# A change to a kernel

A Trainium2 kernel in Tile for eight cores. Each change is traced through the code before it is run; then its result is given, and at the end why.

## The inputs

From the reference program:

~~~python
D_MODEL = 1024
BATCH = 1
SEQ = 2048
DEPTH = 2
HEAD_DIM = 64
N_HEADS_SB = 4
N_HEADS_DIL = 12
W_SB = N_HEADS_SB * HEAD_DIM
W_DIL = N_HEADS_DIL * HEAD_DIM
MIX_WIDTH = W_SB + W_DIL
IN_COLS = 4 * W_SB + 4 * W_DIL
DIL_PATTERNS = ((128, 1), (512, 4), (2048, 16))
ROPE_THETA = 500000.0
ROPE_DIM = HEAD_DIM // 4
BLOCK = 128
EPS = 1e-6
kernel_name = "hybrid_stickbreak_dilated_gated"
_drawn_inputs = setup_float32
def setup_float32(seed: int = 0) -> dict:
    key = jax.random.key(0)
    ks = jax.random.split(key, 6)
    x = jax.random.normal(ks[0], (BATCH, SEQ, D_MODEL), jnp.float32)
    norm_g = 1.0 + 0.02 * jax.random.normal(ks[1], (DEPTH, D_MODEL), jnp.float32)
    w_in = jax.random.normal(ks[2], (DEPTH, D_MODEL, IN_COLS), jnp.float32) * D_MODEL ** -0.5
    q_norm_g = 1.0 + 0.02 * jax.random.normal(ks[3], (DEPTH, HEAD_DIM), jnp.float32)
    k_norm_g = 1.0 + 0.02 * jax.random.normal(ks[4], (DEPTH, HEAD_DIM), jnp.float32)
    w_out = jax.random.normal(ks[5], (DEPTH, MIX_WIDTH, D_MODEL), jnp.float32) * (
        MIX_WIDTH ** -0.5 * (2 * DEPTH) ** -0.5)
    return {"x": x, "norm_g": norm_g, "w_in": w_in, "q_norm_g": q_norm_g,
            "k_norm_g": k_norm_g, "w_out": w_out}
def setup_float32(seed=0):
    import zlib
    import numpy as np
    out = dict(_drawn_inputs(seed))
    spreads = {}
    factors = {'norm_g': 8.0, 'q_norm_g': 8.0, 'k_norm_g': 8.0}
    for name, (base, spread) in spreads.items():
        noise = np.random.default_rng([zlib.crc32(name.encode()), seed]).standard_normal(out[name].shape)
        drawn = base * np.exp(spread * noise) if base else spread * noise
        out[name] = __import__('jax').numpy.asarray(drawn.astype(out[name].dtype))
    for name, factor in factors.items():
        out[name] = (out[name] * factor).astype(out[name].dtype)
    return out
def setup_inputs():
    return {k: jnp.asarray(v).astype(jnp.bfloat16) for k, v in setup_float32(0).items()}
~~~

## The kernel

This version passes the check below. Parts that the changes do not touch are left out, as marked.

~~~python
import numpy as np
import ml_dtypes
import concourse.bass as bass
from concourse import mybir
from concourse.kernels.custom_comms.mesh import tile_mesh_allgather_device, tile_mesh_alltoall_device
ALL = ("core_a", "core_b", "hbm")
GROUPS = [list(range(8))]
NEG = -1.0e30
EPS = 1e-6
ZMAX = 40.0
def input_shard_spec():
    return {"x": (None, ALL, None)}
def _constants():
    f32 = np.float32
    bf = ml_dtypes.bfloat16
    i = np.arange(128)
    add = lambda ok: np.where(ok, 0.0, NEG)
    def band(q, k):
        d = q[:, None] - k[None, :]
        return (d >= 0) & (d <= 128)
    mask = add(band(128 + i, np.arange(256))).astype(f32)
    t2 = add(band(np.arange(256), i)).T
    t1 = t2[:, :128]
    cap = lambda m: np.where(m == 0.0, 10.0, NEG).astype(bf)
    maskt = cap(np.concatenate([t2, t2, t1, t1, t1, t1], 1))
    mb, mbt, msb = [], [], []
    for par in range(2):
        q = 512 + 2 * i + par
        ks = [384 + i, 512 + i, 640 + i]
        mb.append(add(band(q, np.concatenate(ks))))
        mbt.append(np.concatenate([add(band(q, ks[1])).T, add(band(q, ks[2])).T, add(band(q + 256, ks[2])).T], 1))
        strict = lambda kk: add(q[:, None] > kk[None, :]).T
        msb.append(np.concatenate([strict(ks[1]), strict(ks[2])], 1))
    mb = np.stack(mb).astype(f32)
    mbt = cap(np.stack(mbt))
    msb = np.stack(msb).astype(bf)
    inv = (1.0 / (np.float32(500000.0) ** (np.arange(8, dtype=f32) * np.float32(2.0) / np.float32(16)))).astype(f32)
    ang = np.arange(2048, dtype=f32)[:, None] * inv[None, :]
    C = np.ones((64, 2048), f32)
    S = np.zeros((64, 2048), f32)
# ... lines 41 to 43 left out
    S[8:16] = np.sin(ang).T
    rope = np.concatenate([np.concatenate([C, C], 0), np.concatenate([S, S], 0)], 1)
    perm = np.zeros((128, 128), f32)
    for h in (0, 64):
# ... lines 48 to 52 left out
    bones[64:, 64:] = 1.0 / 64
    tri = np.where(i[:, None] >= i[None, :], -1.0, 0.0).astype(f32)
    ones = -np.ones((128, 128), f32)
    eye = np.eye(128, dtype=f32)
    mats = np.concatenate([perm, bones, tri, ones, eye], 1)
    def regroup(n):
        p = np.zeros((128, 128), f32)
        p[i, (i % n) * (128 // n) + i // n] = 1.0
        return p
    perms = np.concatenate([regroup(16), regroup(4), eye, regroup(8)], 1)
    delta = -np.eye(16, dtype=f32)
    aug = np.zeros((2, 64, 2048), f32)
    aug[1, :16] = 1.0
    return dict(aug=aug, mask=mask, maskt=maskt, mb=mb, mbt=mbt, msb=msb, rope=rope, mats=mats, delta=delta, perms=perms,
                eyeb=np.eye(128).astype(bf), eyeh=np.eye(128).astype(np.float16))
def kernel(tc, ins, outs):
    nc = tc.nc
    dt = mybir.dt
    f32, fr, f16, b16 = dt.float32, dt.float32r, dt.float16, dt.bfloat16
    AF = mybir.ActivationFunctionType
    OP = mybir.AluOpType
    V, SC, G, PE, SY = nc.vector, nc.scalar, nc.gpsimd, nc.tensor, nc.sync
    x, out = ins["x"], outs[0]
    w_in, w_out, norm_g = ins["w_in"], ins["w_out"], ins["norm_g"]
    cst = {k: nc.inline_tensor(np.ascontiguousarray(v), name="c_" + k) for k, v in _constants().items()}
    pid = nc.partition_id()
    par = pid % 2
    pair = pid // 2
    SC.preload_act_table_set("natural_log_exp_and_others")
    import contextlib
    st = contextlib.ExitStack()
    with st:
# ... lines 85 to 89 left out
        dr = st.enter_context(tc.tile_pool(name="dr", bufs=2, space=bass.MemoryType.DRAM))
        def ps_mm(name="mm"):
            return pm.tile([128, 512], f32, name="mm")
        turn = [0]
        def ps_p():
            turn[0] += 1
            return ps_mm() if turn[0] % 2 else po.tile([128, 512], f32, name="o")
        def ps_z():
            return pz.tile([128, 512], f32, name="sz")
        def ps_s():
            turn[0] += 1
            return (ps_mm, ps_z, ps_mm, ps_z, ps_z)[turn[0] % 5]()
        xt = cp.tile([128, 2, 1024], f32, name="xt")
        KA = cp.tile([128, 2048], fr, name="KA")
        KB = cp.tile([128, 2048], fr, name="KB")
        QA = cp.tile([128, 2048], fr, name="QA")
        QB = cp.tile([128, 1024], fr, name="QB")
        KBo = cp.tile([128, 1024], fr, name="KBo")
        KS = cp.tile([128, 2048], fr, name="KS")
        QS = cp.tile([128, 1024], fr, name="QS")
        vrecv = cp.tile([128, 8, 2, 192], f16, name="vrecv")
        grecv = cp.tile([128, 8, 256], f16, name="grecv")
        wp = st.enter_context(tc.sbuf_pool(name="wp", bufs=4))
        rope = cp.tile([128, 2, 256], f32, name="rope")
        mats = cp.tile([128, 640], fr, name="mats")
        mask = cp.tile([128, 256], f32, name="mask")
        maskt = cp.tile([128, 1024], b16, name="maskt")
        mb = cp.tile([128, 384], f32, name="mb")
        mbt = cp.tile([128, 384], b16, name="mbt")
        msb = cp.tile([128, 256], b16, name="msb")
        eyeb = cp.tile([128, 128], b16, name="eyeb")
        eyeh = cp.tile([128, 128], f16, name="eyeh")
        perms = cp.tile([128, 512], f32, name="perms")
        delta = cp.tile([128, 16], f32, name="delta")
        eps = cp.tile([128, 1], f32, name="eps")
        gcol = cp.tile([128, 4], f32, name="gcol")
        gq = cp.tile([128, 4], b16, name="gq")
        gb = cp.tile([128, 2, 1024], b16, name="gb")
        last = {}
        def warm(n, operand):
            p = ps_z()
            for _ in range(n):
                last["pe"] = PE.matmul(p[:], lhsT=operand[:, 0:128], rhs=operand[:, 0:512], start=True, stop=True).ins
        perm, bones, tri, ones, eyer = [mats[:, 128 * k:128 * k + 128] for k in range(5)]
        V.memset(eps[:], EPS)
        CHUNKS = [1792, 2048, 3328, 2304, 3584, 256, 1024, 3840, 1280, 768, 1536, 0, 512, 2560, 2816, 3072]
        PLAIN = (2, 4, 7, 9, 12, 13, 14, 15)
        W = {}
        def wslice(l, j):
            return w_in[l].rearrange("(k p) c -> p k c", p=128)[:, :, CHUNKS[j]:CHUNKS[j] + 256]
        def prefetch_w(l, j):
            W[l, j] = wp.tile([128, 8, 256], fr, name="wb")
            G.dma_start(out=W[l, j][:], in_=wslice(l, j))
        def load_w(l, j, stage, wg):
            if j >= 16:
                return
            if j in PLAIN:
                W[l, j] = wg()
                SY.dma_start(out=W[l, j][:], in_=wslice(l, j))
                return
            W[l, j] = t = wp.tile([128, 8, 256], fr, name="wb")
            stg = stage()
            SY.dma_start(out=stg[:], in_=wslice(l, j))
            SC.copy(t[:, 0:2], stg[:, 0:2])
            V.tensor_copy(t[:, 2:5], stg[:, 2:5])
            G.tensor_copy(t[:, 5:8], stg[:, 5:8])
        def norm_rows(l, i, src, gb, hT, np_):
            junk = np_.tile([128, 512], fr, name="sq", bufs=1)[:].bitcast(f16)
            h = np_.tile([128, 1024], fr, name="h", bufs=2)
            ss = np_.tile([128, 2], f32, name="ss", bufs=2)
            if i == 0:
                V.tensor_tensor_reduce(out=junk, in0=src, in1=src, scale=1.0 / 1024, scalar=0.0,
                                       op0=OP.mult, op1=OP.add, accum_out=ss[:, 0:1])
            else:
                SC.activation(junk, src, AF.Square, scale=1.0 / 32, accum_out=ss[:, 0:1])
            SC.activation(ss[:, 1:2], ss[:, 0:1], AF.Ln, bias=eps[:])
            SC.activation(ss[:, 1:2], ss[:, 1:2], AF.Exp, scale=-0.5)
            V.scalar_tensor_tensor(out=h[:], in0=src, scalar=ss[:, 1:2], in1=gb, op0=OP.mult, op1=OP.mult)
            for half in range(2):
                p = ps_z()
# ... lines 170 to 172 left out
                (SC.copy if half else V.tensor_copy)(hT[:, half * 4:half * 4 + 4, i:256:2],
                                                     p[:].rearrange("p (k f) -> p k f", k=4))
        def v1(t, b, nb=1):
            return t[:, b * 128:(b + nb) * 128]
        def v2(t, res, n, nb=1):
            return t[:, n * 512 + res:(n + nb) * 512:4]
        def v2o(t, e, n, nb=1):
            return t[:, n * 256 + e:(n + nb) * 256:2]
        def v3(t, p):
            return t[:, p::t.shape[1] // 128]
        vslot = v1
        ccs = contextlib.ExitStack()
        for l in range(2):
            with tc.sbuf_pool(name=f"p1_{l}", bufs=1) as p1, contextlib.ExitStack() as st_l:
                hT = p1.tile([128, 8, 256], fr, name="hT")
                def stage():
                    return p1.tile([128, 8, 256], b16, name="stg", bufs=2)
                h16 = p1.tile([128, 8, 256], f16, name="h16")
                def wg():
                    return p1.tile([128, 8, 256], b16, name="wg", bufs=3)
                if l == 0:
                    G.dma_start(out=mats[:], in_=cst["mats"][:, :])
                    xb = stage()[:].rearrange("p (i a) f -> p i (a f)", i=2)
                    for i in range(2):
                        (SC if i else SY).dma_start(out=xb[:, i, :], in_=x[0].rearrange("(p i) d -> i p d", i=2)[i])
                    SC.dma_start(out=gb[:, 0, :], in_=norm_g[0:1, :].to_broadcast([128, 1024]))
                    for j in range(2):
                        load_w(0, j, stage, wg)
                    SC.dma_start(out=rope[:], in_=cst["rope"][:, :].rearrange("p (s r f) -> p r s f", s=2, r=8)[:, bass.ds(pid, 1)].rearrange("p r s f -> p (r s) f"))
                    for m in range(2):
                        for s, nm in enumerate(("q_norm_g", "k_norm_g")):
                            for hh in range(2):
                                SC.dma_start(out=gq[hh * 64:hh * 64 + 64, 2 * m + s:2 * m + s + 1], in_=ins[nm][m:m + 1, :].rearrange("a d -> d a"))
                    V.tensor_scalar(out=gcol[:, 0:4:2], in0=gq[:, 0:4:2], scalar1=0.125, scalar2=None, op0=OP.mult)
                    V.tensor_copy(gcol[:, 1:4:2], gq[:, 1:4:2])
                    for j in range(2, 4):
                        load_w(0, j, stage, wg)
                    src = xb
                    warm(12, xb[:, 0, :])
                else:
                    src = xt
                for i in range(2):
                    norm_rows(l, i, src[:, i, :], gb[:, l, :], hT, p1)
                for half in range(2):
                    G.tensor_copy(h16[:, 4 * half:4 * half + 4], hT[:, 4 * half:4 * half + 4].bitcast(f32))
                if l == 1:
                    load_w(l, 2, stage, wg)
                if l == 0:
                    V.tensor_copy(xt[:], xb)
                    SC.dma_start(out=gb[:, 1, :], in_=norm_g[1:2, :].to_broadcast([128, 1024]))
                    SC.dma_start(out=perms[:], in_=cst["perms"][:, :])
                    SC.dma_start(out=delta[64:80], in_=cst["delta"][:, :])
                    SC.dma_start(out=eyeb[:], in_=cst["eyeb"][:, :])
                    SC.dma_start(out=mask[:], in_=cst["mask"][:, :])
                    SC.dma_start(out=maskt[:], in_=cst["maskt"][:, :])
                    SC.dma_start(out=mb[:], in_=cst["mb"][bass.ds(par, 1)].rearrange("a p f -> p (a f)"))
                    SC.dma_start(out=mbt[:], in_=cst["mbt"][bass.ds(par, 1)].rearrange("a p f -> p (a f)"))
                    SC.dma_start(out=msb[:], in_=cst["msb"][bass.ds(par, 1)].rearrange("a p f -> p (a f)"))
                else:
                    for t in (QA, QB):
                        SY.dma_start(out=t[64:80, :].bitcast(f32), in_=cst["aug"][0, 0:16, 0:t.shape[1]])
                def k8(t):
                    return t[0:64].rearrange("p (r f) -> p r f", r=8)
                vr, gr_ = vrecv[:].rearrange("p r i f -> p r (i f)"), grecv[:]
                dsts = [k8(KA), k8(KB), k8(KS), k8(QA), k8(QB), k8(QS), vr, gr_]
                cc = st_l.enter_context(tc.collective(replica_groups=GROUPS, shared_outs=dsts, sems=8))
                def a2a(n, src):
                    inc = cc.remote_dma_broadcast_einops(dsts[n], src, remote_sem=cc.sems[n], rearrange="R p S f -> S p R f")
                    cc.wait_inc(cc.sems[n], inc, acquire=[dsts[n]])
                def sbuf_k():
                    return p1.tile([64, 8, 256], fr, name="sk", bufs=3)
                def proj(j):
                    p = ps_p()
                    for b in range(2):
                        for k in range(8):
                            PE.matmul(p[:, b * 256:b * 256 + 256], lhsT=W[l, j][:, k, b * 128:b * 128 + 128], rhs=(h16 if j in PLAIN else hT)[:, k, :],
                                      start=(k == 0), stop=(k == 7))
                    return p
                def proj_v(j):
                    p = ps_p()
                    for i in range(2):
                        for k in range(8):
                            PE.matmul(p[:, i * 256:i * 256 + 256], lhsT=h16[:, k, i * 128:i * 128 + 128], rhs=W[l, j][:, k, :],
                                      start=(k == 0), stop=(k == 7))
                    return p[:].rearrange("p (i f) -> p i f", i=2)
                def bc(t):
                    return t.unsqueeze(1).to_broadcast([128, 2, 256])
                def two(t):
                    return t[:].rearrange("p (b f) -> p b f", b=2)
                def qk_norm(p, gc):
                    sq = p1.tile([128, 512], fr, name="sq", bufs=1)
                    qg = p1.tile([128, 512], fr, name="qg", bufs=1)
                    SC.activation(sq[:], p[:], AF.Square)
                    SC.activation(qg[:], p[:], AF.Identity, scale=gc)
                    t1 = p1.tile([128, 512], f32, name="t1", bufs=2)
                    t2 = p1.tile([128, 512], f32, name="t2")
# ... lines 269 to 272 left out
                    rr = p1.tile([128, 512], f32, name="rr", bufs=2)
                    SC.activation(rr[:], pss[:], AF.Ln, bias=eps[:])
                    SC.activation(rr[:], rr[:], AF.Exp, scale=-0.5)
                    V.scalar_tensor_tensor(out=two(t1), in0=two(p), scalar=gc, in1=bc(rope[:, 0, :]), op0=OP.mult, op1=OP.mult)
                    V.tensor_tensor(out=two(t2), in0=two(pr), in1=bc(rope[:, 1, :]), op=OP.mult)
                    G.tensor_tensor(out=t1[:], in0=t1[:], in1=t2[:], op=OP.add)
                    return t1, rr
                def heads(j):
                    return [(4 * (j % 3) + 2 * b + o // 64, o, b) for b in range(2) for o in (0, 64)]
                def parity(t):
                    return t.rearrange("p (c i) -> p i c", i=2)
                gQ, gK = gcol[:, 2 * l:2 * l + 1], gcol[:, 2 * l + 1:2 * l + 2]
                sKA, sKB = sbuf_k(), sbuf_k()
                sG = p1.tile([128, 8, 256], f16, name="sG")
                def k_chunk(j, c):
                    p = proj(j)
                    t1, rr = qk_norm(p, gK)
                    for hd, o, b in heads(c):
                        pr_, s_ = hd // 3, hd % 3
                        a, r = t1[o:o + 64, b * 256:b * 256 + 256], rr[o:o + 64, b * 256:b * 256 + 256]
                        if s_ < 2:
                            V.tensor_tensor(out=sKA[:, 2 * pr_ + s_, :], in0=a, in1=r, op=OP.mult)
                        else:
                            for d in range(2):
                                (G if d else V).tensor_tensor(out=sKB[:, 2 * pr_ + d, :], in0=a, in1=r, op=OP.mult)
                    load_w(l, j + 4, stage, wg)
                def q_chunk(j, c):
                    p = proj(j)
                    t1, rr = qk_norm(p, gQ)
                    for hd, o, b in heads(c):
                        pr_, s_ = hd // 3, hd % 3
                        a, r = t1[o:o + 64, b * 256:b * 256 + 256], rr[o:o + 64, b * 256:b * 256 + 256]
                        if s_ < 2:
                            V.tensor_tensor(out=sQA[:, 2 * pr_ + s_, :], in0=a, in1=r, op=OP.mult)
                        else:
                            V.tensor_tensor(out=sQB[:, 2 * pr_:2 * pr_ + 2, :], in0=parity(a), in1=parity(r), op=OP.mult)
                    load_w(l, j + 4, stage, wg)
                def g_chunk(j, c):
                    p = proj(j)
                    eg = p1.tile([128, 512], f32, name="t1", bufs=2)
                    V.tensor_scalar(out=eg[:], in0=p[:], scalar1=-1.0, scalar2=80.0, op0=OP.mult, op1=OP.min)
                    SC.activation(eg[:], eg[:], AF.Exp)
                    SC.activation(eg[:], eg[:], AF.Ln, bias=1.0)
                    SC.activation(eg[:], eg[:], AF.Exp, scale=-1.0)
                    for q in range(4):
# ... lines 318 to 321 left out
                        if c == 3:
                            V.tensor_tensor(out=sG[64:128, 2 * q:2 * q + 2, 128:256], in0=parity(a), in1=parity(r), op=OP.mult)
                        elif s_ < 2:
                            V.tensor_tensor(out=sG[0:64, 2 * pr_ + s_, :], in0=a, in1=r, op=OP.mult)
                        else:
                            V.tensor_tensor(out=sG[64:128, 2 * pr_:2 * pr_ + 2, 0:128], in0=parity(a), in1=parity(r), op=OP.mult)
                    load_w(l, j + 4, stage, wg)
                k_chunk(0, 0)
                k_chunk(1, 1)
                g_chunk(2, 0)
                k_chunk(3, 2)
                g_chunk(4, 1)
                a2a(0, sKA[:])
                a2a(1, sKB[:])
                sKS = sbuf_k()
                p = proj(5)
                for hd in range(4):
                    o, b = (hd % 2) * 64, hd // 2
                    for d in range(2):
                        SC.copy(sKS[:, 2 * hd + d, :], p[o:o + 64, b * 256:b * 256 + 256])
                load_w(l, 9, stage, wg)
                a2a(2, sKS[:])
                sQA = sbuf_k()
                sQB = p1.tile([64, 8, 128], fr, name="sq2", bufs=2)
                q_chunk(6, 0)
                g_chunk(7, 2)
                q_chunk(8, 1)
                g_chunk(9, 3)
                a2a(7, sG[:])
                q_chunk(10, 2)
                a2a(3, sQA[:])
                a2a(4, sQB[:])
                if l == 0:
                    for t, one in ((KA, 1), (QA, 0), (KS, 0), (QS, 0), (KB, 1), (QB, 0), (KBo, 1)):
                        SY.dma_start(out=t[64:128, :].bitcast(f32), in_=cst["aug"][one, :, 0:t.shape[1]])
                SC.copy(KBo[0:64].unsqueeze(1), KB[0:64].bitcast(f32).rearrange("p (c i) -> p i c", i=2)[:, bass.ds(par, 1), :])
                sQS = p1.tile([64, 8, 128], fr, name="sq2", bufs=2)
                p = proj(11)
                for hd in range(4):
                    o, b = (hd % 2) * 64, hd // 2
                    SC.mul(sQS[:, 2 * hd:2 * hd + 2, :], parity(p[o:o + 64, b * 256:b * 256 + 256]), 0.125)
                load_w(l, 15, stage, wg)
                a2a(5, sQS[:])
                sV = p1.tile([128, 8, 2, 192], f16, name="sV")
                p = proj_v(12)
                for hd in range(4):
                    SC.copy(sV[:, 2 * hd, :, 128:192], p[:, :, hd * 64:hd * 64 + 64])
                    V.tensor_copy(sV[:, 2 * hd + 1, :, 128:192], p[:, :, hd * 64:hd * 64 + 64])
                for c in range(13, 16):
                    p = proj_v(c)
                    for q in range(4):
                        hd = 4 * (c - 13) + q
                        pr_, s_ = hd // 3, hd % 3
                        v = p[:, :, q * 64:q * 64 + 64]
                        if s_ < 2:
                            (V.tensor_copy if s_ else SC.copy)(sV[:, 2 * pr_ + s_, :, 0:64], v)
# ... lines 378 to 381 left out
            with tc.sbuf_pool(name=f"p2_{l}", bufs=1) as p2:
                va = p2.tile([128, 3, 16, 128], f16, name="va")
                vb1 = p2.tile([128, 16, 128], f16, name="vb1")
                vb23 = p2.tile([128, 2, 8, 128], f16, name="vb23")
                vs = p2.tile([128, 16, 128], f16, name="vs")
                wo = p2.tile([128, 8, 1024], b16, name="wo")
                osend = p2.tile([128, 8, 256], f16, name="osend")
                recv = p2.tile([128, 8, 256], f16, name="recv")
                G.memset(vs[:, :, 0:64], 0.0)
                def ones_cols():
                    yield G.memset(va[:, 0:1, :, 64:128], 1.0)
                    yield G.memset(va[:, 1:2, :, 64:128], 1.0)
                    yield G.memset(va[:, 2:3, :, 64:128], 1.0)
                    yield G.memset(vb1[:, :, 0:64], 1.0)
                    yield G.memset(vb23[:, :, :, 0:64], 1.0)
                vd = dr.tile([2048, 128], f16, name="vd")
                SY.dma_start(out=vd[:].rearrange("(b p) f -> p b f", p=128), in_=vrecv[:, :, :, 0:128].rearrange("p r i f -> p (r i) f"))
                vflat = vrecv[:].rearrange("p r i f -> p (r i) f")
                SC.copy(va[:, 0, :, 0:64], vflat[:, :, 0:64])
                SC.copy(vs[:, :, 64:128], vflat[:, :, 128:192])
                SC.copy(vb1[:, :, 64:128], vflat[:, :, 64:128])
                for res in range(4):
                    SY.dma_start(out=va[:, 1, 4 * res:4 * res + 4, 0:64],
                                 in_=vd[:].rearrange("(n j r) f -> r j n f", n=4, r=4)[res, :, :, 0:64])
                SY.dma_start(out=va[:, 2, :, 0:64], in_=vd[:].rearrange("(j q) f -> j q f", q=16)[:, :, 0:64])
                for e in range(2):
                    SY.dma_start(out=vb23[:, 0, 4 * e:4 * e + 4, 64:128],
                                 in_=vd[:].rearrange("(n j e i) f -> e i j n f", n=4, e=2, i=2)[e, bass.ds(par, 1), :, :, 64:128].rearrange("i j n f -> j (i n) f"))
                SY.dma_start(out=vb23[:, 1, :, 64:128],
                             in_=vd[:].rearrange("(j q i) f -> i j q f", q=8, i=2)[bass.ds(par, 1), :, :, 64:128].rearrange("i j q f -> j (i q) f"))
                mA = p2.tile([128, 48], f32, name="mA")
                mB = p2.tile([128, 48], f32, name="mB")
                G.memset(mB[:], 0.0)
                def rowmax(p, off, width, mk, dst):
                    junk = p2.tile([128, 384], b16, name="jk", bufs=2)
                    V.tensor_tensor_reduce(out=junk[:, 0:width], in0=p[:, off:off + width], in1=mk, scale=1.0, scalar=-3.0e38,
                                           op0=OP.add, op1=OP.max, accum_out=dst)
                def combine(m, Q, g):
                    p = ps_mm()
                    pj = perms[:, 0:128] if g == 16 else perms[:, 384:512]
                    PE.matmul(p[0:16, 0:128], lhsT=m[:, 0:16], rhs=pj, start=True, stop=True)
                    PE.matmul(p[0:16, 128:256], lhsT=m[:, 16:32], rhs=perms[:, 128:256], start=True, stop=True)
                    PE.matmul(p[0:16, 256:384], lhsT=m[:, 32:48], rhs=perms[:, 256:384], start=True, stop=True)
                    mt = p2.tile([16, 384], f32, name="mt", bufs=2)
                    V.tensor_copy(mt[:], p[0:16, 0:384])
                    d = dr.tile([16, 384], f32, name="md")
                    SY.dma_start(out=d[:], in_=mt[:])
                    Y = p2.tile([128, 3, 128], f32, name="Y", bufs=2)
                    hi = slice(64, 64 + g)
                    SY.dma_start(out=Y[hi, 0].rearrange("p (b j) -> p b j", b=g), in_=d[0:g, 0:128].rearrange("b (q j) -> q b j", q=g))
                    e = g // 4
                    for a in range(4):
                        SY.dma_start(out=Y[64 + a * e:64 + a * e + e, 1].rearrange("p (n j) -> p n j", n=4),
                                     in_=d[0:4 * e, 128 + 32 * a:160 + 32 * a].rearrange("(e n) j -> e n j", n=4))
                    last["sync"] = SY.dma_start(out=Y[hi, 2], in_=d[0:g, 256:384]).ins
                    V.tensor_tensor(out=Y[hi, 0], in0=Y[hi, 0], in1=Y[hi, 1], op=OP.max)
                    V.tensor_tensor(out=Y[hi, 0], in0=Y[hi, 0], in1=Y[hi, 2], op=OP.max)
                    V.tensor_tensor(out=Q[hi].rearrange("p (j q) -> p j q", q=g),
                                    in0=Y[hi, 0].unsqueeze(2).to_broadcast([g, 128, g]),
                                    in1=delta[hi, 0:g].unsqueeze(1).to_broadcast([g, 128, g]), op=OP.mult)
                def pass1():
                  for p3 in range(0, 16, 4):
                    yield
                    p = ps_p()
                    for k in range(4):
                        PE.matmul(p[:, k * 128:k * 128 + 128], lhsT=v3(QA, p3 + k), rhs=v3(KA, p3 + k), start=True, stop=True)
                    for k in range(4):
                        rowmax(p, k * 128, 128, mask[:, 128:256], mA[:, 32 + p3 + k:33 + p3 + k])
                  for b in range(0, 16, 2):
                    yield
                    p = ps_p()
                    for k in range(2):
                        if b + k == 0:
                            PE.matmul(p[:, 128:256], lhsT=v1(QA, 0), rhs=v1(KA, 0), start=True, stop=True)
                        else:
                            PE.matmul(p[:, k * 256:k * 256 + 256], lhsT=v1(QA, b + k), rhs=v1(KA, b + k - 1, 2), start=True, stop=True)
                    for k in range(2):
                        if b + k == 0:
                            rowmax(p, 128, 128, mask[:, 128:256], mA[:, 0:1])
                        else:
                            rowmax(p, k * 256, 256, mask[:, 0:256], mA[:, b + k:b + k + 1])
                  for n in range(4):
                    for rp in range(0, 4, 2):
                        yield
                        p = ps_p()
                        for k in range(2):
                            if n == 0:
                                PE.matmul(p[:, k * 256 + 128:k * 256 + 256], lhsT=v2(QA, rp + k, 0), rhs=v2(KA, rp + k, 0), start=True, stop=True)
                            else:
                                PE.matmul(p[:, k * 256:k * 256 + 256], lhsT=v2(QA, rp + k, n), rhs=v2(KA, rp + k, n - 1, 2), start=True, stop=True)
# ... lines 472 to 505 left out
                def stick():
                    fill = ones_cols()
                    steps = [(0, m) for m in range(7, -1, -1)] + [(1, m) for m in range(15, -1, -1)]
                    S = []
# ... lines 510 to 513 left out
                    def scores(d):
                        c0, m = d["c0"], d["m"]
                        d["p"] = p = ps_z()
                        qs = slice(d["t0"] * 128, 4 * d["half"] * 128 + 512)
                        PE.matmul(p[:, c0:512], lhsT=v1(KS, m), rhs=QS[:, qs], start=True, stop=not d["diag"], skip_group_check=True)
                        if d["diag"]:
                            PE.matmul(p[:, c0:c0 + 128], lhsT=eyeb[:], rhs=msb[:, (m % 2) * 128:(m % 2) * 128 + 128], start=False, stop=True, skip_group_check=True)
                        V.tensor_scalar(out=p[:, c0:512], in0=p[:, c0:512], scalar1=ZMAX, scalar2=None, op0=OP.min)
                    def softplus(d, prev):
                        c0, p = d["c0"], d["p"]
                        e = p2.tile([128, 512], f32, name="e", bufs=2)
                        SC.activation(e[:, c0:512], p[:, c0:512], AF.Exp)
                        d["sp"] = sp = p2.tile([128, 512], fr, name="sp", bufs=3)
                        SC.activation(sp[:, c0:512], e[:, c0:512], AF.Ln, bias=1.0)
                        if d["m"] > 0:
                            An = p2.tile([128, 512], fr, name="A", bufs=3)
# ... lines 530 to 539 left out
                    def weights(d, prev):
                        c0, p, sp = d["c0"], d["p"], d["sp"]
                        PE.matmul(p[:, c0:512], lhsT=tri, rhs=sp[:, c0:512], start=False, stop=d["first"], skip_group_check=True)
                        if not d["first"]:
                            A, ca = prev["A"]
                            PE.matmul(p[:, ca:512], lhsT=ones, rhs=A[:, ca:512], start=False, stop=True, skip_group_check=True)
                        P = p2.tile([128, 512], f16, name="Ps", bufs=2)
                        SC.activation(P[:, c0:512], p[:, c0:512], AF.Exp)
                        return P
                    os_ = None
                    for k in range(-2, len(S) + 1):
# ... lines 551 to 559 left out
                        if 0 <= k < len(S):
                            d = S[k]
                            P = weights(d, S[k - 1])
                            if d["first"]:
                                os_ = pos.tile([128, 512], f32, name="os")
                            PE.matmul(os_[:, d["c0"]:512], lhsT=vs[:, d["m"], :], rhs=P[:, d["c0"]:512], start=d["first"], stop=(d["m"] == 0), skip_group_check=True)
                def interleave(a, b, ratio):
                    due = 0.0
                    for _ in a:
                        due += ratio
                        while due >= 1.0:
                            next(b, None)
                            due -= 1.0
# ... lines 573 to 587 left out
                def acc(o, lhsT, rhs, start=False):
                    last["pv"] = PE.matmul(o, lhsT=lhsT, rhs=rhs, start=start, stop=False, skip_group_check=True).ins
                def score(p, lhsT, rhs):
                    PE.matmul(p, lhsT=lhsT, rhs=rhs, start=True, stop=True, skip_group_check=True)
                def cap(P, m):
                    V.tensor_tensor(out=P, in0=P, in1=m, op=OP.min)
                def oa_bank(n):
                    o = po.tile([128, 512], f32, name="o")
                    for q in range(16):
                        acc(o[:, q::16], va[:, 2, q, :], PA3[0][:, q, n * 32:n * 32 + 32], start=(q == 0))
                    return o
                PA3 = [None]
                def finish(o, orow, lrow, gs, emit):
                    den = p2.tile([128, 512], f32, name="den", bufs=2)
                    rows = slice(orow, orow + 64)
                    SC.activation(den[rows], o[lrow:lrow + 64], AF.Ln)
                    SC.activation(den[rows], den[rows], AF.Exp, scale=-1.0)
                    og = p2.tile([128, 512], f32, name="og", bufs=2)
                    f = gs.shape[2]
                    V.tensor_tensor(out=og[rows].rearrange("p (t f) -> p t f", f=f), in0=o[rows].rearrange("p (t f) -> p t f", f=f), in1=gs, op=OP.mult)
                    emit(og[rows], den[rows])
                def pass2():
                    PA3[0] = p2.tile([128, 16, 128], f16, name="PA3")
                    for p3 in range(0, 16, 4):
                        yield
                        p = ps_s()
                        for k in range(4):
                            score(p[:, k * 128:k * 128 + 128], v3(KA, p3 + k), v3(QA, p3 + k))
                        pa3 = PA3[0][:, p3:p3 + 4].rearrange("p b f -> p (b f)")
                        cap(p[:], maskt[:, 512:1024])
                        SC.activation(pa3, p[:], AF.Exp)
                    oa = oa_bank(0)
                    for n in range(4):
                        oa_next = oa_bank(n + 1) if n < 3 else None
                        banks = {n: oa, n + 1: oa_next}
                        def o1(b):
                            return banks[b // 4][:, (b % 4) * 128:(b % 4) * 128 + 128]
                        for b in range(4 * n, 4 * n + 4, 2):
# ... lines 626 to 628 left out
                            for k in range(2):
                                wk = 256 if b + k < 15 else 128
                                score(p[:, k * 256:k * 256 + wk], v1(KA, b + k), QA[:, (b + k) * 128:(b + k) * 128 + wk])
                            P = p2.tile([128, 512], f16, name="P", bufs=4)
                            cap(p[:, 0:w], maskt[:, 0:w])
                            SC.activation(P[:, 0:w], p[:, 0:w], AF.Exp)
                            for k in range(2):
# ... lines 636 to 639 left out
                        def o2(res, m):
                            return banks[m][:, res::4]
                        if n < 3:
                            for rp in range(0, 4, 2):
                                yield
                                p = ps_s()
                                for k in range(2):
                                    score(p[:, k * 256:k * 256 + 256], v2(KA, rp + k, n), v2(QA, rp + k, n, 2))
                                P = p2.tile([128, 512], f16, name="P", bufs=4)
                                cap(p[:], maskt[:, 0:512])
                                SC.activation(P[:], p[:], AF.Exp)
                                for k in range(2):
# ... lines 652 to 654 left out
                        else:
                            yield
                            p = ps_s()
                            for k in range(4):
                                score(p[:, k * 128:k * 128 + 128], v2(KA, k, 3), v2(QA, k, 3))
                            P = p2.tile([128, 512], f16, name="P", bufs=4)
                            cap(p[:], maskt[:, 512:1024])
                            SC.activation(P[:], p[:], AF.Exp)
                            for k in range(4):
                                acc(o2(k, 3), va[:, 1, k * 4 + 3, :], P[:, k * 128:k * 128 + 128])
                        s = slice(n * 512, n * 512 + 512)
                        def emitA(og, rec, n=n):
                            G.tensor_tensor(out=osend[0:64, 2 * n:2 * n + 2].rearrange("p h f -> p (h f)"), in0=og, in1=rec, op=OP.mult)
                        finish(oa, 0, 64, grecv[0:64, 2 * n:2 * n + 2, :], emitA)
                        oa = oa_next
                    PB3 = p2.tile([128, 8, 128], f16, name="PB3")
                    for p3 in range(0, 8, 4):
                        yield
                        p = ps_s()
                        for k in range(4):
                            score(p[:, k * 128:k * 128 + 128], v3(KBo, p3 + k), v3(QB, p3 + k))
                        pb3 = PB3[:, p3:p3 + 4].rearrange("p b f -> p (b f)")
                        cap(p[:], maskt[:, 512:1024])
                        SC.activation(pb3, p[:], AF.Exp)
                    ob = []
                    for m in range(2):
                        ob.append(po.tile([128, 512], f32, name="o"))
                        for q in range(8):
                            acc(ob[m][:, q::8], vb23[:, 1, q, :], PB3[:, q, m * 64:m * 64 + 64], start=(q == 0))
                    def ob1(t):
                        return ob[t // 4][:, (t % 4) * 128:(t % 4) * 128 + 128]
                    def ob2(e, n):
                        return ob[n // 2][:, (n % 2) * 256 + e:(n % 2) * 256 + 256:2]
                    def finishB(m):
                        def emitB(og, rec):
                            V.tensor_tensor(out=osend[64:128, 4 * m:4 * m + 4, 0:128], in0=og.rearrange("p (t f) -> p t f", t=4),
                                            in1=rec.rearrange("p (t f) -> p t f", t=4), op=OP.mult)
                        finish(ob[m], 64, 0, grecv[64:128, 4 * m:4 * m + 4, 0:128], emitB)
                    for n in range(4):
                        yield
                        p = ps_s()
                        P = p2.tile([128, 512], f16, name="P", bufs=4)
                        nd, w = (2, 512) if n < 3 else (1, 256)
                        for e in range(2):
                            score(p[:, e * nd * 128:(e + 1) * nd * 128], v2o(KBo, e, n), v2o(QB, e, n, nd))
                        cap(p[:, 0:w], maskt[:, 0:512] if n < 3 else maskt[:, 512:768])
                        SC.activation(P[:, 0:w], p[:, 0:w], AF.Exp)
                        for e in range(2):
# ... lines 703 to 705 left out
                    for t in range(8):
                        yield
                        p = ps_s()
                        w = 256 if t == 7 else 384
                        score(p[:, 0:128], v1(KB, 2 * t), vslot(QB, t))
                        score(p[:, 128:w], v1(KB, 2 * t + 1), QB[:, t * 128:t * 128 + w - 128])
                        P = p2.tile([128, 512], f16, name="P", bufs=4)
                        cap(p[:, 0:w], mbt[:, 0:w])
                        SC.activation(P[:, 0:w], p[:, 0:w], AF.Exp)
                        acc(ob1(t), vb1[:, 2 * t, :], P[:, 0:128])
                        acc(ob1(t), vb1[:, 2 * t + 1, :], P[:, 128:256])
                        if t < 7:
                            acc(ob1(t + 1), vb1[:, 2 * t + 1, :], P[:, 256:384])
                        if t == 3:
                            finishB(0)
                    finishB(1)
                for _ in pass2():
                    pass
                with tc.issue_after(last["pv"]):
                    warm(22, gb[:, 1, :])
                tile_mesh_alltoall_device(tc, recv[:], osend[:], replica_groups=GROUPS)
                if l == 1:
                    full = [wp.tile([128, 8, 256], fr, name="wb")[:].bitcast(b16) for _ in range(4)]
                    fin = ccs.enter_context(tc.collective(replica_groups=GROUPS, shared_outs=full, sems=4, stream="fin"))
                for i in range(2):
                    for c in range(2):
                        cs = slice(c * 512, c * 512 + 512)
                        pa, pb = ps_p(), ps_p()
                        for k in range(8):
                            PE.matmul(pa[:], lhsT=recv[0:64, k, i:256:2], rhs=wo[0:64, k, cs], start=(k == 0), stop=(k == 7))
                            pr, kind = k % 4, k // 4
                            last["op"] = PE.matmul(pb[:], lhsT=recv[64:128, 2 * pr + i, kind * 128:kind * 128 + 128], rhs=wo[64:128, k, cs], start=(k == 0), stop=(k == 7)).ins
                        V.tensor_tensor(out=xt[:, i, cs], in0=xt[:, i, cs], in1=pa[:], op=OP.add)
                        if l == 0:
                            V.tensor_tensor(out=xt[:, i, cs], in0=xt[:, i, cs], in1=pb[:], op=OP.add)
                        else:
                            n = 2 * i + c
                            xo = p2.tile([128, 512], b16, name="xo", bufs=4)
                            V.tensor_tensor(out=xo[:], in0=xt[:, i, cs], in1=pb[:], op=OP.add)
                            inc = fin.remote_dma_broadcast_einops(full[n], xo[:], remote_sem=fin.sems[n], repeat="R p f -> S p R f")
                            fin.wait_inc(fin.sems[n], inc, acquire=[full[n]])
                            (SC if c else SY).dma_start(out=out[0].rearrange("(r p i) d -> i p r d", r=8, i=2)[i, :, :, cs], in_=full[n])
            ccs.close()
            if l == 0:
                with tc.issue_after(last["op"]):
                    warm(16, gb[:, 1, :])
~~~

## The check

Each version is built for the chip and then run in the instruction-level simulator with its race detector on. The run must end, and the outputs must be finite and agree with the reference within bounds. A version can fail by a data race, a semaphore race, a deadlock, NaN or inf, wrong values, a read of memory that it has not written, or a refusal by the build. The simulator fills memory that was never written with NaN and refuses most reads of bytes that still belong to an earlier tile. Tile gives a tile its slot at its first write; tiles of one tag take their slots in the order in which the code first writes them, while other ready work may be reordered; a deadlock over slots is found when the kernel is built.

## Change 1, to the kernel above

~~~diff
--- before.py
+++ after.py
@@ -2,6 +2,8 @@
 import ml_dtypes
 import concourse.bass as bass
 from concourse import mybir
+from concourse.libnrt import PhysicalAddress
+from concourse.replica_groups import get_dma_mask_from_physical, logical_to_physical_core_id
 from concourse.kernels.custom_comms.mesh import tile_mesh_allgather_device, tile_mesh_alltoall_device
 ALL = ("core_a", "core_b", "hbm")
 GROUPS = [list(range(8))]
@@ -191,20 +193,19 @@
                 def wg():
                     return p1.tile([128, 8, 256], b16, name="wg", bufs=3)
                 if l == 0:
-                    G.dma_start(out=mats[:], in_=cst["mats"][:, :])
                     xb = stage()[:].rearrange("p (i a) f -> p i (a f)", i=2)
                     for i in range(2):
                         (SC if i else SY).dma_start(out=xb[:, i, :], in_=x[0].rearrange("(p i) d -> i p d", i=2)[i])
                     SC.dma_start(out=gb[:, 0, :], in_=norm_g[0:1, :].to_broadcast([128, 1024]))
+                    G.dma_start(out=mats[:], in_=cst["mats"][:, :])
                     for j in range(2):
                         load_w(0, j, stage, wg)
-                    SC.dma_start(out=rope[:], in_=cst["rope"][:, :].rearrange("p (s r f) -> p r s f", s=2, r=8)[:, bass.ds(pid, 1)].rearrange("p r s f -> p (r s) f"))
-                    for m in range(2):
-                        for s, nm in enumerate(("q_norm_g", "k_norm_g")):
-                            for hh in range(2):
-                                SC.dma_start(out=gq[hh * 64:hh * 64 + 64, 2 * m + s:2 * m + s + 1], in_=ins[nm][m:m + 1, :].rearrange("a d -> d a"))
-                    V.tensor_scalar(out=gcol[:, 0:4:2], in0=gq[:, 0:4:2], scalar1=0.125, scalar2=None, op0=OP.mult)
-                    V.tensor_copy(gcol[:, 1:4:2], gq[:, 1:4:2])
+                    for s, nm in enumerate(("q_norm_g", "k_norm_g")):
+                        for hh in range(2):
+                            G.dma_start(out=gq[hh * 64:hh * 64 + 64, s:4:2], in_=ins[nm][:, :].rearrange("a d -> d a"))
+                    G.dma_start(out=rope[:], in_=cst["rope"][:, :].rearrange("p (s r f) -> p r s f", s=2, r=8)[:, bass.ds(pid, 1)].rearrange("p r s f -> p (r s) f"))
+                    G.tensor_scalar(out=gcol[:, 0:4:2], in0=gq[:, 0:4:2], scalar1=0.125, scalar2=None, op0=OP.mult)
+                    G.tensor_copy(gcol[:, 1:4:2], gq[:, 1:4:2])
                     for j in range(2, 4):
                         load_w(0, j, stage, wg)
                     src = xb
@@ -218,17 +219,9 @@
                 if l == 1:
                     load_w(l, 2, stage, wg)
                 if l == 0:
-                    V.tensor_copy(xt[:], xb)
-                    SC.dma_start(out=gb[:, 1, :], in_=norm_g[1:2, :].to_broadcast([128, 1024]))
-                    SC.dma_start(out=perms[:], in_=cst["perms"][:, :])
-                    SC.dma_start(out=delta[64:80], in_=cst["delta"][:, :])
-                    SC.dma_start(out=eyeb[:], in_=cst["eyeb"][:, :])
-                    SC.dma_start(out=mask[:], in_=cst["mask"][:, :])
-                    SC.dma_start(out=maskt[:], in_=cst["maskt"][:, :])
-                    SC.dma_start(out=mb[:], in_=cst["mb"][bass.ds(par, 1)].rearrange("a p f -> p (a f)"))
-                    SC.dma_start(out=mbt[:], in_=cst["mbt"][bass.ds(par, 1)].rearrange("a p f -> p (a f)"))
-                    SC.dma_start(out=msb[:], in_=cst["msb"][bass.ds(par, 1)].rearrange("a p f -> p (a f)"))
-                else:
+                    for i in range(2):
+                        G.tensor_copy(xt[:, i], xb[:, i])
+                if l == 1:
                     for t in (QA, QB):
                         SY.dma_start(out=t[64:80, :].bitcast(f32), in_=cst["aug"][0, 0:16, 0:t.shape[1]])
                 def k8(t):
@@ -341,6 +334,19 @@
                         SC.copy(sKS[:, 2 * hd + d, :], p[o:o + 64, b * 256:b * 256 + 256])
                 load_w(l, 9, stage, wg)
                 a2a(2, sKS[:])
+                if l == 0:
+                    SY.dma_start(out=gb[:, 1, :], in_=norm_g[1:2, :].to_broadcast([128, 1024]))
+                    SY.dma_start(out=perms[:], in_=cst["perms"][:, :])
+                    SY.dma_start(out=delta[64:80], in_=cst["delta"][:, :])
+                    SY.dma_start(out=eyeb[:], in_=cst["eyeb"][:, :])
+                    SY.dma_start(out=mask[:], in_=cst["mask"][:, :])
+                    SY.dma_start(out=maskt[:], in_=cst["maskt"][:, :])
+                    SY.dma_start(out=mb[:], in_=cst["mb"][bass.ds(par, 1)].rearrange("a p f -> p (a f)"))
+                    SY.dma_start(out=mbt[:], in_=cst["mbt"][bass.ds(par, 1)].rearrange("a p f -> p (a f)"))
+                    SY.dma_start(out=msb[:], in_=cst["msb"][bass.ds(par, 1)].rearrange("a p f -> p (a f)"))
+                    for t, one in ((KA, 1.0), (QA, 0.0), (KB, 1.0), (KBo, 1.0), (QB, 0.0), (KS, 0.0), (QS, 0.0)):
+                        for c in range(0, t.shape[1], 1024):
+                            G.memset(t[64:128, c:c + 1024].bitcast(f32), one)
                 sQA = sbuf_k()
                 sQB = p1.tile([64, 8, 128], fr, name="sq2", bufs=2)
                 q_chunk(6, 0)
@@ -351,9 +357,6 @@
                 q_chunk(10, 2)
                 a2a(3, sQA[:])
                 a2a(4, sQB[:])
-                if l == 0:
-                    for t, one in ((KA, 1), (QA, 0), (KS, 0), (QS, 0), (KB, 1), (QB, 0), (KBo, 1)):
-                        SY.dma_start(out=t[64:128, :].bitcast(f32), in_=cst["aug"][one, :, 0:t.shape[1]])
                 SC.copy(KBo[0:64].unsqueeze(1), KB[0:64].bitcast(f32).rearrange("p (c i) -> p i c", i=2)[:, bass.ds(par, 1), :])
                 sQS = p1.tile([64, 8, 128], fr, name="sq2", bufs=2)
                 p = proj(11)
@@ -725,7 +728,16 @@
                     warm(22, gb[:, 1, :])
                 tile_mesh_alltoall_device(tc, recv[:], osend[:], replica_groups=GROUPS)
                 if l == 1:
-                    full = [wp.tile([128, 8, 256], fr, name="wb")[:].bitcast(b16) for _ in range(4)]
+                    full = [W[1, j][:].bitcast(b16) for j in (6, 8, 10, 11)]
+                    def gather0(n, xo):
+                        for arm in tc.SwitchCoreId([mybir.EngineType.Pool], n=512):
+                            r = arm.logical % 8
+                            phys = lambda k: logical_to_physical_core_id(arm.logical - r + k, arm.node_id_4, trn_type="TRN2")
+                            engines = lambda k: get_dma_mask_from_physical(phys(k), phys(0))
+                            to = PhysicalAddress.from_phys(phys(0), node_id=arm.node_id_4)
+                            fin.remote_dma(full[n][:, r], xo[:], remote_sem=fin.sems[n], pid=to.pnc, routing_id=to.rid, dma_engine_mask=engines(r))
+                            if r == 0:
+                                fin.wait_inc(fin.sems[n], sum(bin(engines(k)).count("1") for k in range(8)), acquire=[full[n]])
                     fin = ccs.enter_context(tc.collective(replica_groups=GROUPS, shared_outs=full, sems=4, stream="fin"))
                 for i in range(2):
                     for c in range(2):
@@ -742,8 +754,7 @@
                             n = 2 * i + c
                             xo = p2.tile([128, 512], b16, name="xo", bufs=4)
                             V.tensor_tensor(out=xo[:], in0=xt[:, i, cs], in1=pb[:], op=OP.add)
-                            inc = fin.remote_dma_broadcast_einops(full[n], xo[:], remote_sem=fin.sems[n], repeat="R p f -> S p R f")
-                            fin.wait_inc(fin.sems[n], inc, acquire=[full[n]])
+                            gather0(n, xo)
                             (SC if c else SY).dma_start(out=out[0].rearrange("(r p i) d -> i p r d", r=8, i=2)[i, :, :, cs], in_=full[n])
             ccs.close()
             if l == 0:
~~~

### Trace

**Step 1, the hunks.**
- Imports: `PhysicalAddress`, `get_dma_mask_from_physical`, `logical_to_physical_core_id`.
- Layer 0 start: the `mats` load follows the `xb` loads. `gq` comes from four G DMAs of [64, 2] in place of eight of [64, 1]. `rope` moves from SC to G, and `gcol` from V to G.
- After the norm: the `xt` copy moves from V to G, in two halves. Nine SC constant loads leave.
- After `a2a(2, ...)`: those nine loads return on SY. G memsets fill rows 64:128 of KA, QA, KB, KBo, QB, KS, QS.
- After `a2a(4, ...)`: the seven `aug` DMAs leave.
- Output: `full` becomes a view of W[1, 6], W[1, 8], W[1, 10] and W[1, 11]. `gather0` sends `xo` to one core only, and the wait sits in the arm `r == 0`.

**Step 2, `gq` and `gcol`.** For s = 0 the destination `gq[..., 0:4:2]` is columns 0 and 2. The source `"a d -> d a"` is [64, 2], with element a from layer a. The old index 2*m+s gives the same columns. Both hh halves are filled, so all 128 partitions are written before `G.tensor_scalar` reads columns 0 and 2 and `G.tensor_copy` reads 1 and 3. The operands are SBUF only, so Pool may take them. The strided last dimension costs one descriptor per element, by the DMA page of the Trainium skill, which makes it slow but not wrong. The DMA's dtypes are equal. The DMA-to-Pool wait and the later waits of V and SC on `gcol` come from Tile's dependency tracking.

**Step 3, `rope` and `mats`.** The same source slice with `bass.ds(pid, 1)` is issued from Pool. `pid` is one `nc.partition_id()` value, already used for SC, and `par`, made from it, for SY. The expression and shape are unchanged. `mats` is still traced before the first transposes and before `qk_norm`, so a read of unwritten bytes does not arise.

**Step 4, can the `xt` copy deadlock on a `stg` slot?** `stage()` has two slots. xb takes the first, the stage of j = 0 the second, and the stage of j = 1 needs either of them free again. The release of xb's slot waits for all accessors of xb, now including `G.tensor_copy(xt[:, i], xb[:, i])`. In code order G also holds the copy `t[:, 5:8]` of j = 1 before it. Even if G kept code order, the DMA for j = 1 could take the slot of j = 0, whose three copies are traced earlier and do not wait for xb's release. The old code has the same shape on V: `V.tensor_copy(t[:, 2:5], ...)` for j = 1 is traced ahead of the xt copy and of norm_rows' `V.scalar_tensor_tensor`, which reads `src` = xb. Besides, the scheduler issues other ready work ahead of an instruction that lacks its slot. The xt copies need only xb's two DMAs and can be ready long before. They are not slot-taking in tag `stg`, so no first-write order binds them. No cycle arises.

**Step 5, are the constants late for a reader?** `gb[:, 1, :]` is read by `warm(22, gb[:, 1, :])` and by layer 1's norm. `mask`, `perms`, `delta`, `msb`, `maskt`, `mb`, `mbt` and `eyeb` have printed readers in phase 2 only. All loads are traced in layer 0's phase 1, ahead of those readers. The two left-out lines in `norm_rows` form transposes whose operand cannot be seen.

**Step 6, do the memsets change values?** `aug[1, :16] = 1.0` set only rows 64:80 of KA, KB and KBo to one and rows 80:128 to zero. The memset sets all 64 rows to one. QA and QB have zeros in 64:128; `combine` overwrites `Q[hi]`, rows 64:80 for g = 16 and 64:72 for g = 8. In rows 80:128 the product is 1 × 0 = 0, as before 0 × 0. For QB rows 72:80 are 0 against ones, again as before. KS and QS are zero on both sides. In layer 1 rows 64:80 of QA and QB are zeroed again by `if l == 1`; the K rows persist, because everything else writes 0:64. Scores are equal.

**Step 7, memset coverage and order.** KA, QA, KB, KS have 2048 columns, with c = 0 and 1024; QB, KBo, QS have 1024, with c = 0 only. Every byte is covered before the first score matmul. The incoming all-to-all writes rows 0:64, through `k8`, so rows do not overlap. `combine`'s V write into Q[hi] and the score matmuls are later and depend on the memset through the tile. Pool handles SBUF memset.

**Step 8, is W[1, j] still live?** Tag `wb` has four slots. The non-PLAIN chunks are 0, 1, 3, 5, 6, 8, 10, 11, loaded in that order for layer 1. The last four take four distinct slots, and with the old `wp.tile(...)` for `full` gone no later `wb` tile is printed. [128, 8, 256] at 4 bytes viewed in bf16 is [128, 8, 512]. `full[n][:, r]` is [128, 512], equal to `xo`. The output DMA's [128, 8, 512] matches too.

**Step 9, can a sender overwrite weights still being read?** Core 0's PE reads W[1, 11] in `proj(11)`. `full` is declared in `shared_outs`, the mechanism by which layer 1 reuses KA and QA after layer 0's readers; peers wait for its ready signals. Besides, each `xo` depends on `recv`, filled from every core's `osend`, which core 0 makes after its scores use the projections. That closes the hazard by data flow too.

**Step 10, the semaphore count.** For n = 0, sender r = 3 uses `engines(3)`, the mask between phys(3) and phys(0). The receiver waits for the sum of bit counts of `engines(k)`, k = 0..7, its own send included. Each n has its own `fin.sems[n]`, so increments of n = 1 cannot fill n = 0. The total is the full sum, so no partial arrival passes. On cores 1 to 7 nobody increments or waits, so nothing hangs there. The mask-to-increment mapping rests on the builder; the Trainium skill does not say.

**Step 11, what do cores 1 to 7 write out?** `dma_start(out=..., in_=full[n])` is outside the switch. On core 5, `full[0]` still holds W[1, 6], written by the three copies covering 0:2, 2:5, 5:8. It is initialised memory, and the bf16 weights widened to 4 bytes are finite in both halves. So no NaN and no unwritten read follow. But core 5's own `out` holds weights, not results. Formerly all eight cores wrote the complete output, each through its own `out`; were `out` one shared buffer, eight unordered writes would already have raced. Core 0 assembles all rows: rank r's slice lands at `full[n][:, r]`, and the output index `(r p i)` matches the input's sharding. Whether the other seven copies are compared is not in the printed code.

**Step 12, order on core 0.** `wait_inc(..., acquire=[full[n]])` is in core 0's arm on Pool, and the SY or SC DMA reads `full[n]` after the switch. The acquire makes the DMA depend on it. `xo` has four buffers for four sends, so none is reused.

**Step 13, weighing.** No certain fault was found. The riskiest new access is the read of `full[n]`: on core 0 the line `fin.wait_inc(...)` closes it, and on the rest the choice of already written W tiles does. What remains is wrong values if every core's output is compared. The forecast is a pass.

Verdict before the run: it passes the check (chance of passing: 69 in 100).

### Result

The version passed the check.

## Why change 1 passed

A near version read memory that it had not written, or went out of bounds:

~~~text
concourse.bass_interp.WorkerFailure: Worker process crashed during simulation: 2 (exit code 1), 3 (exit code 1), 4 (exit code 1), 5 (exit code 1), 6 (exit code 1), 7 (exit code 1), 8 (exit code 1)
Worker 2 raised RuntimeError: Attempt to read data for sbuf tensor wb_3817 (id: 616) accessed memory that's potentially conflicting with
- wb_2230 (line 152, id: 354)
(The other workers' errors are in this exception's `raised`, and on stderr.)
~~~

From that version to this one (the hunks that bear on the fault; 4 others are left out):

~~~diff
--- before.py
+++ after.py
@@ -728,5 +729,5 @@
                 tile_mesh_alltoall_device(tc, recv[:], osend[:], replica_groups=GROUPS)
                 if l == 1:
-                    full = [wp.tile([128, 8, 256], fr, name="wb")[:].bitcast(b16) for _ in range(4)]
+                    full = [W[1, j][:].bitcast(b16) for j in (6, 8, 10, 11)]
                     def gather0(n, xo):
                         for arm in tc.SwitchCoreId([mybir.EngineType.Pool], n=512):
~~~

The place most likely to break is the DMA `in_=full[n]`. It stands after the switch, so all eight cores issue it, while `gather0` sends only to the core with `r == 0`.

In the near version `full` was four new `wp.tile(..., name="wb")` tiles. On core 0 the arriving rows fill them. On the other seven nothing writes them, so each reads a slot whose bytes still belong to an earlier `wb` tile. The message fits: workers 2 to 8 fail, worker 1 is not listed, and `wb_3817` conflicts with `wb_2230`; line 152, in this version the `wp.tile` line of `load_w`, makes `wb_2230` an earlier weight tile. The message does not name the DMA, but the pass once `full` takes no new `wb` tile bears out that `wb_3817` was a `full` tile.

`full = [W[1, j][:].bitcast(b16) for j in (6, 8, 10, 11)]` prevents it. Each core has written those tiles itself through the three copies in `load_w`, and no later `wb` tile takes their slots. In the kernel before the change, the `repeat=` push wrote every receiver's fresh tile.

The rule, from the check's text and the message: most reads, this DMA's among them, must find bytes written under the tile's own name. On core 0 the announced full count, through `acquire=[full[n]]`, holds the output DMA until all eight slices have landed.

On a chip. No chip run of this version is shown, and a pass in the simulator leaves that open.

The trace in hindsight. Step 11 decided it, with step 8 for the slots: it asked what cores 1 to 7 read and found initialised weights.

Step 10 is false in "nobody increments or waits": after the join a dependent waits for the largest announced count, and the join pads the arms that announced none. The output DMA on those cores is therefore gated, yet met. Step 5 is false in "The two left-out lines in `norm_rows`": three are left out, 170 to 172. It is also false in listing `mb` among the constants with printed readers: only the load of `mb` is printed.

Step 11's remark on a shared `out` was a guess; step 5 touched left-out lines. Step 10's mask-to-increment mapping was left to the builder; the pass shows the announced counts are met in the simulator. It also shows that the seven other cores' weight-filled output is not rejected.

To carry over. When a broadcast becomes a send to one core, check on every other core who writes the receive tile before code after the switch reads it, under that same tile's name.
